# A change to a kernel

A Trainium2 kernel in Tile. Each change is traced through the code before it is run; then its result is given, and at the end why.

## The inputs

From the reference program:

~~~python
D_MODEL = 1024
BATCH = 1
SEQ = 1024
DEPTH = 2
N_MEM = 256
A_HEADS = 4
A_QK_DIM = 64
A_V_DIM = 2 * A_QK_DIM
A_QK_COLS = A_HEADS * 2 * A_QK_DIM
A_WIDTH = A_HEADS * A_V_DIM
POOL_WINDOWS = (2, 4, 8, 16)
POOL_GROUPS = len(POOL_WINDOWS)
POOL_GROUP_DIM = (D_MODEL // 2) // POOL_GROUPS
POOL_WIDTH = POOL_GROUPS * POOL_GROUP_DIM
EVEN_IN = 2 * A_QK_COLS + A_WIDTH + POOL_WIDTH
EVEN_MIX = A_WIDTH + POOL_WIDTH
CONV_WIDTH = 3
CONV_DIM = D_MODEL
X_HEADS = 4
X_HEAD_DIM = D_MODEL // X_HEADS
D_FF = 4 * D_MODEL
REL_BUCKETS = 32
REL_MAX_EXACT = REL_BUCKETS // 2
REL_MAX_DIST = 128
Q_BLOCK = 128
N_EVEN = (DEPTH + 1) // 2
N_ODD = DEPTH // 2
EPS = 1e-6
kernel_name = "hybrid_diffattn_pool_shortconv_trunk"
_drawn_inputs = setup_inputs
def setup_inputs(seed: int = 0) -> dict:
    key = jax.random.key(seed)
    ks = iter(jax.random.split(key, 32))
    f32 = jnp.float32
    def nrm(shape, scale):
        return jax.random.normal(next(ks), shape, f32) * scale
    def gain(shape):
        return 1.0 + nrm(shape, 0.02)
    return {
        "x": nrm((BATCH, SEQ, D_MODEL), 1.0),
        "mem": nrm((BATCH, N_MEM, D_MODEL), 1.0),
        "rel_bias": nrm((REL_BUCKETS, A_HEADS), 0.5),
        "mem_norm_g": gain((D_MODEL,)),
        "norm_mix_g": gain((DEPTH, D_MODEL)),
        "norm_xattn_g": gain((DEPTH, D_MODEL)),
        "norm_mlp_g": gain((DEPTH, D_MODEL)),
        "final_norm_g": gain((D_MODEL,)),
        "ab_w_in": nrm((N_EVEN, D_MODEL, EVEN_IN), D_MODEL ** -0.5),
        "ab_w_out": nrm((N_EVEN, EVEN_MIX, D_MODEL), EVEN_MIX ** -0.5),
        "lambda_q1": nrm((N_EVEN, A_QK_DIM), 0.1),
        "lambda_k1": nrm((N_EVEN, A_QK_DIM), 0.1),
        "lambda_q2": nrm((N_EVEN, A_QK_DIM), 0.1),
        "lambda_k2": nrm((N_EVEN, A_QK_DIM), 0.1),
        "subln_g": gain((N_EVEN, A_V_DIM)),
        "pool_w": nrm((N_EVEN, POOL_GROUPS, POOL_GROUP_DIM, POOL_GROUP_DIM), POOL_GROUP_DIM ** -0.5),
        "pool_scale": 1.0 + nrm((N_EVEN, POOL_WIDTH), 0.1),
        "conv_w_in": nrm((N_ODD, D_MODEL, 3 * CONV_DIM), D_MODEL ** -0.5),
        "conv_w": nrm((N_ODD, CONV_WIDTH, CONV_DIM), CONV_WIDTH ** -0.5),
        "conv_w_out": nrm((N_ODD, CONV_DIM, D_MODEL), CONV_DIM ** -0.5),
        "xattn_wq": nrm((DEPTH, D_MODEL, D_MODEL), D_MODEL ** -0.5),
        "xattn_wkv": nrm((DEPTH, D_MODEL, 2 * D_MODEL), D_MODEL ** -0.5),
        "xattn_wo": nrm((DEPTH, D_MODEL, D_MODEL), D_MODEL ** -0.5),
        "mlp_w1": nrm((DEPTH, D_MODEL, D_FF), D_MODEL ** -0.5),
        "mlp_w2": nrm((DEPTH, D_FF, D_MODEL), D_FF ** -0.5),
    }
def setup_inputs(seed=0):
    import zlib
    import numpy as np
    out = dict(_drawn_inputs(seed))
    spreads = {}
    factors = {'mem_norm_g': 8.0,
     'norm_xattn_g': 8.0,
     'final_norm_g': 8.275,
     'lambda_q1': 8.0,
     'subln_g': 4.846,
     'norm_mlp_g': 2.817}
    for name, (base, spread) in spreads.items():
        noise = np.random.default_rng([zlib.crc32(name.encode()), seed]).standard_normal(out[name].shape)
        drawn = base * np.exp(spread * noise) if base else spread * noise
        out[name] = __import__('jax').numpy.asarray(drawn.astype(out[name].dtype))
    for name, factor in factors.items():
        out[name] = (out[name] * factor).astype(out[name].dtype)
    return out
~~~

## The kernel

This version passes the check below. Parts that the changes do not touch are left out, as marked.

~~~python
import math
from contextlib import ExitStack
import numpy as np
import concourse.bass as bass
import concourse.tile as tile
from concourse import mybir
from concourse._compat import with_exitstack
from concourse.masks import make_identity
F32 = mybir.dt.float32
F32R = mybir.dt.float32r
AF = mybir.ActivationFunctionType
ALU = mybir.AluOpType
AX = mybir.AxisListType
P = 128
D = 1024
S = 1024
KT = D // P
M = 256
H = 512
EPS = 1e-6
NEG = -1.0e30
LAMBDA_INIT = 0.8 - 0.6 * math.exp(0.0)
NSLOT = 44
WR = 4
RATE = 1.9
YGAP = 6
GROUPS = (3, 2, 1, 0)
IN_ORDER = {mybir.EngineType.PE, mybir.EngineType.Activation, mybir.EngineType.DVE}
G_MIX, G_X, G_MLP, G_FIN, G_MEM = (0, 8), (16, 24), (32, 40), 48, 56
C_CONV, C_PSC, C_SUB = 64, 88, 92
NVEC = 93
@with_exitstack
def hybrid_trunk(ctx: ExitStack, tc: tile.TileContext, xT, memT, vecs, lams, rel, onehot, negrow, invcnt,
                 w_qk0, w_in, w_out, pool_w, conv_in, conv_out, wq, wkv, wo, w1, w2, out):
    nc = tc.nc
    cp = ctx.enter_context(tc.tile_pool(name="cp", bufs=1))
    sb = ctx.enter_context(tc.tile_pool(name="sb", bufs=1))
    small = ctx.enter_context(tc.tile_pool(name="small", bufs=8))
    pp = ctx.enter_context(tc.tile_pool(name="pp", bufs=2, space=bass.MemoryType.PSUM))
    dp = ctx.enter_context(tc.tile_pool(name="dp", bufs=1, space=bass.MemoryType.DRAM))
    def slot(name, dt=F32, shape=(P, S)):
        return sb.tile(list(shape), dt, tag="A", bufs=NSLOT, name=name)
    def pair(name, shape=(P, S)):
        return slot(f"{name}h", F32R, shape), slot(f"{name}l", F32R, shape)
    def psg(name, shape=(P, S)):
        return pp.tile(list(shape), F32, tag="g", bufs=2, name=name)
    def psb(name, shape=(P, H), tag="b"):
        return pp.tile(list(shape), F32, tag=tag, bufs=2, name=name)
    def f32(t):
        return t.bitcast(F32)
    def half(h):
        return slice(h * H, (h + 1) * H)
    def cut(hi, lo, src, scale=None):
        if scale is None:
            nc.scalar.activation(hi, src, AF.Copy)
            nc.vector.tensor_sub(lo, src, f32(hi))
        else:
            nc.scalar.activation(hi, src, AF.Copy, scale=scale)
            nc.vector.scalar_tensor_tensor(lo, src, scale, f32(hi), op0=ALU.mult, op1=ALU.subtract)
    FLAT = (P, KT, P)
    order = [(FLAT, w_in[8])]
    for h in range(1, 4):
        order.append((FLAT, w_in[12 + GROUPS[h - 1]]))
        order += [(FLAT, w_in[4 * i + h]) for i in range(3)]
    order.append((FLAT, w_in[12 + GROUPS[3]]))
    for l in range(2):
        order += [((P, 2, H), wkv[l, c, kp]) for c in range(4) for kp in range(4)]
    order += [(FLAT, w_out[n]) for n in range(KT)]
    for l in range(2):
        if l == 1:
            for j in range(KT):
                order += [(FLAT, conv_in[i * KT + j]) for i in (1, 2, 0)]
            order += [(FLAT, conv_out[n]) for n in range(KT)]
        order += [(FLAT, wq[l, 2 * p], wq[l, 2 * p + 1]) for p in range(KT // 2)]
        order += [(FLAT, wo[l, n]) for n in range(KT)]
        order += [(FLAT, w1[l, 2 * p], w1[l, 2 * p + 1]) for p in range(4 * KT // 2)]
        order += [(FLAT, w2[l, c, 2 * p], w2[l, c, 2 * p + 1]) for c in range(4) for p in range(KT // 2)]
    tails = {len(order) - 1}
    raws, cuts = {}, []
    state = dict(loaded=0, held=0, group=0, unit=0, used=0)
    def w_load():
        while state["loaded"] < len(order):
            shape, *srcs = order[state["loaded"]]
            if state["held"] + len(srcs) > WR:
                return
            u = state["loaded"]
            raws[u] = []
            for i, src in enumerate(srcs):
                raw = sb.tile(list(shape), F32, tag="wr", bufs=WR, name=f"wr{u}_{i}")
                nc.sync.dma_start(raw, src)
                raws[u].append(raw)
            state["held"] += len(srcs)
            state["loaded"] += 1
    def w_cut():
        u, g = state["unit"], state["group"]
        if u >= len(order):
            return
        shape = list(order[u][0])
        raw = raws[u]
        hi = sb.tile(shape, F32R, tag="wh", bufs=2, name=f"wh{u}_{g}")
        lo = sb.tile(shape, F32R, tag="wl", bufs=2, name=f"wl{u}_{g}")
        done = False
        if len(raw) == 1:
            cut(hi, lo, raw[0])
            done = True
        else:
            a, b = raw[0], raw[1]
            if g == 0 and u in tails:
                t = sb.tile(shape, F32, tag="wt", bufs=1, name=f"wt{u}")
                raw.append(t)
                nc.vector.tensor_add(t[:, 4:], b[:, :4], b[:, 4:])
                nc.vector.tensor_sub(t[:, :4], b[:, :4], a[:, :4])
                nc.vector.tensor_sub(b[:, :4], a[:, :4], t[:, 4:])
                cut(hi, lo, a)
                nc.vector.tensor_add(a[:, 4:], a[:, 4:], b[:, :4])
            elif u in tails:
                if g < 3:
                    cut(hi, lo, raw[g])
                else:
                    cut(hi[:, :4], lo[:, :4], a[:, 4:])
                    done = True
            elif g == 0:
                t = sb.tile(shape, F32, tag="wt", bufs=1, name=f"wt{u}")
                raw.append(t)
                nc.vector.tensor_add(t[:, 4:], b[:, :4], b[:, 4:])
                nc.vector.tensor_sub(t[:, :4], a[:, :4], t[:, 4:])
                cut(hi, lo, a)
                nc.vector.tensor_sub(a[:, :4], b[:, :4], a[:, :4])
                nc.vector.tensor_add(a[:, 4:], a[:, 4:], t[:, :4])
            elif g == 1:
                cut(hi, lo, raw[2])
            elif g == 2:
                cut(hi, lo, a)
            else:
                cut(hi[:, :4], lo[:, :4], b[:, 4:])
                done = True
        cuts.append((hi, lo))
        state["group"] += 1
        if done:
            state["held"] -= min(len(raw), 2)
            state["unit"] += 1
            state["group"] = 0
            w_load()
    def w_next():
        while len(cuts) < state["used"] + 2 and state["unit"] < len(order):
            w_cut()
        state["used"] += 1
        return cuts[state["used"] - 1]
    class Act:
        def __init__(self):
            self.t = {}
        def part(self, k, i, h):
            return self.t[k][i][:, half(h)]
    class Halves(Act):
        def put(self, name, k, src):
            t = [slot(f"{name}{k}_{h}", F32R) for h in range(2)]
            self.t[k] = t
            for h in range(2):
                cut(t[h][:, :H], t[h][:, H:], src[:, half(h)])
        def part(self, k, i, h):
            return self.t[k][h][:, i * H : (i + 1) * H]
    def steps(outs, w, act, k, ks=KT):
        hi, lo = w
        for wt, i in ((hi, 0), (hi, 1), (lo, 0)):
            for h, ps in outs:
                nc.tensor.matmul(ps, wt[:, k, :], act.part(k, i, h),
                                 start=(k == 0 and wt is hi and i == 0), stop=(k == ks - 1 and wt is lo))
    def gemm(act, name, hooks=None):
        w = w_next()
        ps = psg(name)
        for k in range(KT):
            if hooks and k in hooks:
                hooks[k]()
            steps([(h, ps[:, half(h)]) for h in range(2)], w, act, k)
        return ps
    def gemm_halves(act, name, evac):
        w = w_next()
        for h in range(2):
            ps = psb(f"{name}_{h}", tag="f")
            for k in range(KT):
                steps([(h, ps)], w, act, k)
                yield
            evac(ps, h)
    SPLIT = ((0, 0, 0, True), (0, 1, 1, True), (1, 0, 0, False), (1, 1, 2, True), (2, 0, 0, False), (2, 1, 2, False),
             (3, 0, 0, False))
    ADDS = ([(0, 0)], [(0, 0)], [(0, 1)], [(1, 1)], [(1, 1)], [(0, 1)], [(1, 0)])
    TAIL = ((0, 0, 0, True), (0, 1, 1, True), (1, 0, 0, False), (3, 0, 1, True), (2, 0, 0, False), (1, 1, 2, True),
            (2, 1, 0, True))
    TAIL_ADDS = ([(0, 0)], [(0, 0)], [(0, 1)], [(1, 0)], [(1, 0), (1, 1)], [(1, 1), (0, 1)], [(0, 1)])
    class Split:
        def __init__(self, name):
            self.name, self.g = name, {}
        def group(self, g, j, raw):
            nm = f"{self.name}_{g}_{j}"
            if g < 3:
                self.g[g, j] = pair(nm)
                cut(*self.g[g, j], raw)
            else:
                t = slot(nm, F32R)
                self.g[g, j] = t[:, :H], t[:, H:]
                cut(*self.g[g, j], raw)
        def part(self, g, s, j, i):
            return self.g[g, j][i][:, s * H : (s + 1) * H]
    def combine(r0, r1, t, t4):
        nc.vector.tensor_sub(t[:, H:], r1[:, :H], r0[:, :H])
        nc.vector.tensor_sub(t[:, :H], t[:, H:], r1[:, H:])
        nc.vector.tensor_sub(r1[:, :H], r1[:, :H], r1[:, H:])
        nc.vector.tensor_add(t4, r0[:, H:], t[:, :H])
    def split_gemm(act, name, evac, hooks=None, first=False, tail=False):
# ... lines 210 to 213 left out
        def steps_of(i, ks):
            g, s, b, new = (TAIL if tail else SPLIT)[i]
            w = ws[i // 2]
            for j in ks:
                for n, (a, c) in enumerate(((0, 0), (0, 1), (1, 0))):
                    nc.tensor.matmul(banks[b], w[a][:, 4 * (i % 2) + j, :], act.part(g, s, j, c),
                                     start=(new and j == 0 and n == 0), stop=(j == nk - 1 and n == 2),
                                     skip_group_check=True)
        def out(i):
            with tc.high_priority():
                for n, h in (TAIL_ADDS if tail else ADDS)[i]:
                    evac(n, h, banks[(TAIL if tail else SPLIT)[i][2]], (n, h) not in seen)
                    seen.add((n, h))
        for i in range(7):
            if i % 2 == 0:
                ws.append(w_next())
            for fn in (hooks or {}).get(i, ()):
                fn()
            if first and i < 4:
                if i % 2 == 1:
                    early, late = ((0, 1), (0, 1)) if i == 1 else ((3, 2), (2, 3))
# ... lines 235 to 242 left out
    def merged(*hooks):
        return {i: [f for h in hooks for f in h.get(i, ())] for i in range(7)}
    class Norm:
        def __init__(self, name, d=D):
            self.name, self.d, self.acc, self.rps = name, d, {}, {}
            self.ms = small.tile([P, KT], F32, tag="ms", name=f"{name}_ms")
            self.rcol = small.tile([P, KT], F32, tag="rcol", name=f"{name}_rcol")
            self.rbc = None
        def add(self, src, h=None):
            cs = slice(0, S) if h is None else half(h)
            if None not in self.acc:
                self.acc[None] = slot(f"{self.name}_acc")
                nc.scalar.activation(self.acc[None], src, AF.Square)
            else:
                acc, sq = self.acc[None], slot(f"{self.name}_sq")
                nc.scalar.activation(sq[:, cs], src, AF.Square)
                nc.vector.tensor_add(acc[:, cs], acc[:, cs], sq[:, cs])
        def stage1(self, halves=(0, 1)):
            for h in halves:
                acc = self.acc[None]
                ps = psb(f"{self.name}_n{h}", (P, 4, P))
                for i in range(4):
                    c = (4 * h + i) * P
                    nc.tensor.transpose(ps[:, i, :], acc[:, c : c + P], ident)
                nc.vector.tensor_reduce(self.ms[:, 4 * h : 4 * h + 4], ps, axis=AX.X, op=ALU.add)
            cs = slice(4 * halves[0], 4 * halves[-1] + 4)
            nc.vector.tensor_scalar(self.ms[:, cs], self.ms[:, cs], 1.0 / self.d, EPS, op0=ALU.mult, op1=ALU.add)
            nc.gpsimd.tensor_tensor(self.rcol[:, cs], self.ms[:, cs], mhalf[:, cs], op=ALU.pow)
        def stage2(self, halves=(0, 1)):
            if self.rbc is None:
                self.rbc = slot(f"{self.name}_rbc")
            for h in halves:
                ps = psb(f"{self.name}_b{h}", (P, 4, P))
                for i in range(4):
                    j = 4 * h + i
                    nc.tensor.transpose(ps[:, i, :], self.rcol[:, j : j + 1].to_broadcast([P, P]), ident)
                self.rps[h] = ps.rearrange("p a b -> p (a b)")
                nc.scalar.activation(self.rbc[:, half(h)], self.rps[h], AF.Copy)
    ident = cp.tile([P, P], F32, name="ident")
    make_identity(nc, ident)
    mhalf = cp.tile([P, KT], F32, name="mhalf")
    nc.gpsimd.memset(mhalf, -0.5)
    vec = cp.tile([P, NVEC], F32, name="vec")
    warm = cp.tile([P, KT], F32, name="warm")
    nc.scalar.activation(warm, mhalf, AF.Exp)
    def col(c):
        return vec[:, c : c + 1]
    toep = cp.tile([P, 4, 256], F32, name="toep")
    def bias_tile(h):
        bps = psb(f"bps{h}")
        brow = slot(f"brow{h}")
        nc.tensor.matmul(bps[:, :384], relt[:, h : h + 1].to_broadcast([P, P]), oneh[:, :384],
                         start=True, stop=True)
        nc.vector.tensor_add(brow[:, :384], bps[:, :384], oneh[:, 512:896])
        scr = dp.tile([P, 383], F32, name=f"scr{h}")
        nc.sync.dma_start(scr, brow[:, :383])
        sv = scr[:]
        nc.sync.dma_start(toep[:, h, :],
                          bass.AP(tensor=sv.tensor, offset=sv.offset + 127, ap=[[382, P], [1, 256]]))
    X = Act()
# ... lines 303 to 307 left out
    relt = cp.tile([P, 4], F32, name="relt")
    oneh = slot("oneh")
    lt = cp.tile([P, 4, 64], F32, name="lt")
    icnt = cp.tile([P, 4, 16], F32, name="icnt")
# ... lines 312 to 330 left out
    for k in range(KT):
        X.t[k] = pair(f"X{k}")
        wk = [w0p[k // 4][i][:, k % 4, :] for i in range(2)]
        cut(*wk, w0[k // 4][:, k % 4, :])
        for cs in ([half(0), half(1)] if k == 0 else [slice(0, S)]):
            cut(X.t[k][0][:, cs], X.t[k][1][:, cs], xs[k][:, cs], col(G_MIX[0] + k))
        n0.add(xs[k])
        for j in range(2):
            for a, i in ((0, 0), (0, 1), (1, 0)):
                for h in range(2):
                    nc.tensor.matmul(qk_ps[j][:, half(h)], wk[a][:, j * P : (j + 1) * P], X.part(k, i, h),
                                     start=(k == 0 and a == 0 and i == 0), stop=(k == KT - 1 and a > 0))
        if k >= KT - 2:
            w_cut()
    lp = cp.tile([P, 2, 64], F32, name="lp")
    nc.vector.tensor_mul(lp, lt[:, 0:4:2, :], lt[:, 1:4:2, :])
    ls = cp.tile([P, 2], F32, name="ls")
    nc.vector.tensor_reduce(ls, lp, axis=AX.X, op=ALU.add)
    nc.scalar.activation(ls, ls, AF.Exp)
    nlam = cp.tile([P, 1], F32, name="nlam")
    nc.vector.tensor_sub(nlam, ls[:, 1:2], ls[:, 0:1])
    nc.vector.tensor_scalar_add(nlam, nlam, -LAMBDA_INIT)
    sub_g = cp.tile([P, 1], F32, name="sub_g")
    nc.vector.tensor_scalar_mul(sub_g, col(C_SUB), 1.0 - LAMBDA_INIT)
    def scaled_half(ps, h, scale):
        t = slot("e")[:, :H]
        if scale:
            nc.vector.scalar_tensor_tensor(t, ps, scale, n0.rbc[:, half(h)], op0=ALU.mult, op1=ALU.mult)
        else:
            nc.vector.tensor_mul(t, ps, n0.rbc[:, half(h)])
        return t
    def cut_half(t2, h, t):
        cut(t2[0][:, half(h)], t2[1][:, half(h)], t)
    def q_evac(t2, scale):
        return lambda ps, h: cut_half(t2, h, scaled_half(ps, h, scale))
    def v_evac(t2):
        def run(ps, h):
            t = scaled_half(ps, h, None)
            ps2 = psb("vt", (P, 4, P))
            for i in range(4):
                nc.tensor.transpose(ps2[:, i, :], t[:, i * P : (i + 1) * P], ident)
            cut(t2[0][:, 4 * h : 4 * h + 4, :], t2[1][:, 4 * h : 4 * h + 4, :], ps2)
        return run
    def heads(h):
        return pair(f"q{h}"), pair(f"k{h}"), pair(f"v{h}", (P, KT, P))
    def evacs(qkv):
        return q_evac(qkv[0], 0.125), q_evac(qkv[1], None), v_evac(qkv[2])
    qkv = {0: heads(0)}
    def fill_v0():
        n0.stage1()
        ready, scaled = [], []
        v0 = gemm_halves(X, "v0", lambda ps, h: ready.append((ps, h)))
        for i, _ in enumerate(v0):
            if 1 <= i < 5:
                bias_tile(i - 1)
            if i == 7:
                n0.stage2()
        for h in range(2):
            for j in range(2):
                scaled.append((qkv[0][j], h, scaled_half(qk_ps[j][:, half(h)], h, 0.125 if j == 0 else None)))
                if len(scaled) == 2:
                    cut_half(*scaled.pop(0))
        cut_half(*scaled.pop(0))
        for e in ready:
            v_evac(qkv[0][2])(*e)
    def fill_qkv(h):
        qkv[h] = heads(h)
        for i, ev in enumerate(evacs(qkv[h])):
            yield from gemm_halves(X, f"qkv{h}_{i}", ev)
    fill_v0()
    first.__exit__(None, None, None)
    pw = pair("pw", (P, 4, P))
    cut(*pw, ps_raw)
    y_t, wait = {}, []
    def soon(n, fn):
        wait.append([n, fn])
    def tock():
        for e in list(wait):
            e[0] -= 1
            if e[0] <= 0:
                wait.remove(e)
                e[1]()
    def fill_u(g):
        w = 2 << g
        nm = f"u{g}"
        u = slot(f"{nm}_u")
        def ev(ps, h):
            nc.vector.tensor_mul(u[:, half(h)], ps, n0.rbc[:, half(h)])
        yield from gemm_halves(X, nm, ev)
        cur = {0: u}
        pc = {}
        def level(lvl):
            sh = 1 << lvl
            nxt = slot(f"{nm}_s{lvl}")
            nc.vector.tensor_add(nxt[:, sh:], cur[lvl][:, sh:], cur[lvl][:, : S - sh])
            nc.scalar.activation(nxt[:, :sh], cur[lvl][:, :sh], AF.Copy)
            cur[lvl + 1] = nxt
        def window():
            c, pl = cur[g + 1], slot(f"{nm}_p")
            nc.vector.tensor_mul(c[:, : w - 1], c[:, : w - 1], icnt[:, g, : w - 1])
            nc.vector.scalar_tensor_tensor(pl, c, 1.0 / w, u, op0=ALU.mult, op1=ALU.subtract)
            pc[0], pc[1] = pair(f"{nm}_p")
            cut(pc[0], pc[1], pl)
            soon(8, tail)
        def tail():
            y = slot(f"y{g}")
            y_t[g] = y
            for h in range(2):
                ps2 = psb(f"{nm}_ps2_{h}")
                for n, (a, b) in enumerate(((0, 0), (0, 1), (1, 0))):
                    nc.tensor.matmul(ps2, pw[a][:, g, :], pc[b][:, half(h)], start=(n == 0), stop=(n == 2))
                nc.scalar.activation(y[:, half(h)], ps2, AF.Copy, scale=col(C_PSC + g))
        for lvl in range(g + 1):
            soon(4 + 6 * lvl, lambda lvl=lvl: level(lvl))
        soon(4 + 6 * (g + 1), window)
    o_t = {}
    def attention():
        units = [(h, qi) for h in range(4) for qi in range(KT)]
        st = {}
        def qk(u):
            h, qi = units[u]
            q, k, _ = qkv[h]
            L = (qi + 1) * P
            nm = f"s{h}_{qi}"
            st[u] = dict(negm=small.tile([P, 2], F32, tag="negm", name=f"{nm}_negm"),
                         den=small.tile([P, 2], F32, tag="den", name=f"{nm}_den"),
# ... lines 457 to 460 left out
            c0 = 0
            while c0 < L:
                c1 = c0 + min(max(L - c0, 256), 512)
                for n, (a, b) in enumerate(((0, 0), (0, 1), (1, 0))):
                    for m in range(2):
                        rows = slice(64 * m, 64 * m + 64)
# ... lines 467 to 469 left out
        def soft(u, m):
            h, qi = units[u]
            L = (qi + 1) * P
            s = st[u]
            ps = s["ps", m]
            lo_c = max(L - 256, 0)
            nc.vector.tensor_add(ps[:, lo_c:L], ps[:, lo_c:L], toep[:, h, 256 - (L - lo_c) :])
            nc.vector.tensor_reduce(s["negm"][:, m : m + 1], ps[:, :L], axis=AX.X, op=ALU.max, negate=True)
            nc.scalar.activation(s["pr"][m][:, :L], ps[:, :L], AF.Exp, bias=s["negm"][:, m : m + 1],
                                 accum_out=s["den"][:, m : m + 1])
        def mix(u):
            h, qi = units[u]
            L = (qi + 1) * P
            s = st[u]
            pr = s["pr"]
            rden = small.tile([P, 2], F32, tag="rden", name=f"rden{u}")
            nc.vector.reciprocal(rden, s["den"])
            nc.vector.tensor_mul(rden[:, 1:2], rden[:, 1:2], nlam)
            nc.scalar.activation(pr[0][:, :L], pr[0][:, :L], AF.Copy, scale=rden[:, 0:1])
            nc.vector.scalar_tensor_tensor(pr[0][:, :L], pr[1][:, :L], rden[:, 1:2], pr[0][:, :L],
                                           op0=ALU.mult, op1=ALU.add)
        at = {}
        def turn(u):
            h, qi = units[u]
            p, j = qi // 2, qi % 2
            cs = slice(j * P, (j + 1) * P)
            if j == 0:
                at[h, p] = [pair(f"at{h}_{p}_{g}", (P, 4, 256)) for g in range(p // 2 + 1)]
            a = at[h, p]
            for g in range(len(a)):
                n = min(4, qi + 1 - 4 * g)
                if n <= 0:
                    continue
                tp = psb(f"tp{u}_{g}", (P, 4, P))
                for i in range(n):
                    ki = 4 * g + i
                    nc.tensor.transpose(tp[:, i, :], st[u]["pr"][0][:, ki * P : (ki + 1) * P], ident)
                cut(a[g][0][:, :n, cs], a[g][1][:, :n, cs], tp[:, :n, :])
            if j == 0:
                kz = qi + 1
                for i in range(2):
                    nc.gpsimd.memset(f32(a[kz // 4][i][:, kz % 4, cs]), 0.0)
            del st[u]
        def pv(h, p):
            if p == 0:
                o_t[h] = slot(f"o{h}")
            a, v = at.pop((h, p)), qkv[h][2]
            po = psb(f"po{h}_{p}")
            last = 2 * p + 1
            for ki in range(last + 1):
                for n, (i, j) in enumerate(((0, 0), (0, 1), (1, 0))):
                    nc.tensor.matmul(po[:, :256], v[i][:, ki, :], a[ki // 4][j][:, ki % 4, :],
                                     start=(ki == 0 and n == 0), stop=(ki == last and n == 2))
            nc.scalar.activation(o_t[h][:, p * 256 : (p + 1) * 256], po[:, :256], AF.Copy)
        pend = []
        def later(n, fn):
            pend.append([n, fn])
        def tick():
            for e in list(pend):
                e[0] -= 1
                if e[0] <= 0:
                    pend.remove(e)
                    e[1]()
        def sub_ln(h):
            sn = Norm(f"sub{h}", P)
            sn.add(o_t[h])
            def fin():
                sn.stage2()
                nc.vector.scalar_tensor_tensor(o_t[h], o_t[h], sub_g, sn.rbc, op0=ALU.mult, op1=ALU.mult)
            def mid():
                sn.stage1()
                later(2, fin)
            later(1, mid)
        def pv_last(h):
            pv(h, 3)
            sub_ln(h)
        def cost(u):
            return 1.0 + 5.0 * (units[u][1] + 1) / KT
        qk(0)
        yield 0, cost(0) / 3
        soft(0, 0)
        soft(0, 1)
        yield 0, cost(0) / 3
        for u in range(len(units)):
            h, qi = units[u]
            nx = u + 1 < len(units)
            yield u, cost(u) / 3
            if nx:
                qk(u + 1)
            mix(u)
            tick()
            yield u, cost(u) / 3
            if nx:
                soft(u + 1, 0)
            turn(u)
            if nx:
                soft(u + 1, 1)
            if qi % 2 == 1:
                later(1, (lambda h=h: pv_last(h)) if qi == 7 else (lambda h=h, p=qi // 2: pv(h, p)))
            yield u, cost(u) / 3
        while pend:
            yield len(units), 2.0
            tick()
    mem = {}
    def mem_load():
        mem["raw"] = [slot(f"mem{i}", F32, (P, 4, M)) for i in range(2)]
        for i in range(2):
            nc.sync.dma_start(mem["raw"][i], memT[i])
    def mem_parts():
        mh = mem["raw"]
        acc = slot("macc", F32, (P, 2, M))
        x = [pair(f"mem{i}", (P, 4, M)) for i in range(2)]
        mem["x"] = [x[0][0], x[1][0]], [x[0][1], x[1][1]]
        def squares(i):
            msq = slot(f"msq{i}", F32, (P, 4, M))
            nc.scalar.activation(msq, mh[i], AF.Square)
            nc.vector.tensor_reduce(acc[:, i, :], msq.rearrange("p k m -> p m k"), axis=AX.X, op=ALU.add)
        def parts(k):
            i, kk = k // 4, k % 4
            cut(x[i][0][:, kk, :], x[i][1][:, kk, :], mh[i][:, kk, :], col(G_MEM + k))
        def rms():
            nc.vector.tensor_add(acc[:, 0, :], acc[:, 0, :], acc[:, 1, :])
            ps = psb("mnps", (P, 4, P))
            for i in range(2):
                nc.tensor.transpose(ps[:, i, :], acc[:, 0, i * P : (i + 1) * P], ident)
            ms = small.tile([P, KT], F32, tag="ms", name="mms")
            nc.vector.tensor_reduce(ms[:, :2], ps[:, :2, :], axis=AX.X, op=ALU.add)
            nc.vector.tensor_scalar(ms[:, :2], ms[:, :2], 1.0 / D, EPS, op0=ALU.mult, op1=ALU.add)
            mem["r"] = cp.tile([P, 2], F32, name="rm")
            nc.gpsimd.tensor_tensor(mem["r"], ms[:, :2], mhalf[:, :2], op=ALU.pow)
        for k in range(KT):
            soon(4 + k, lambda k=k: parts(k))
        for i in range(2):
            soon(13 + 2 * i, lambda i=i: squares(i))
        soon(18, rms)
    kvd = {}
    def fill_kv(l):
        pend = []
        for c in range(4):
            nm = f"kv{l}_{c}"
            ps = [psb(f"{nm}_ps{mt}", tag="f") for mt in range(2)]
            for kp in range(4):
                w = w_next()
                for kk in range(2):
                    k = 2 * kp + kk
                    for mt in range(2):
                        for n, (i, j) in enumerate(((0, 0), (0, 1), (1, 0))):
                            nc.tensor.matmul(ps[mt], mem["x"][i][k // 4][:, k % 4, mt * P : (mt + 1) * P],
                                             w[j][:, kk, :],
                                             start=(k == 0 and n == 0), stop=(k == KT - 1 and n == 2))
                        yield
                if kp == 0:
                    for fn in pend:
                        fn()
                    pend = []
            d = dp.tile([P, S], F32, name=f"{nm}_d")
            kvd[l, c] = d
            t = slot(f"{nm}_t", F32, (P, 2, H))
            for mt in range(2):
                nc.scalar.activation(t[:, mt, :], ps[mt], AF.Copy, scale=mem["r"][:, mt : mt + 1])
            if c < 2:
                def fin(nm=nm, t=t, d=d):
                    t2 = slot(f"{nm}_t2", F32, (P, 4, M))
                    for jj in range(2):
                        tp = psb(f"{nm}_tp{jj}", (P, 2, M))
                        for j in range(2):
                            for mt in range(2):
                                nc.tensor.transpose(tp[:, j, mt * P : (mt + 1) * P],
                                                    t[:, mt, (2 * jj + j) * P : (2 * jj + j + 1) * P], ident)
                        nc.scalar.activation(t2[:, 2 * jj : 2 * jj + 2, :], tp, AF.Copy)
                    nc.scalar.dma_start(d, t2.rearrange("p a b -> p (a b)"))
                pend.append(fin)
            else:
                nc.scalar.dma_start(d, t.rearrange("p a b -> p (a b)"))
    def chain():
        for h in range(1, 4):
            yield from fill_u(GROUPS[h - 1])
            if h == 3:
                mem_load()
            yield from fill_qkv(h)
        mem_parts()
        yield from fill_u(GROUPS[3])
        yield from fill_kv(0)
    fill = chain()
    done = 0
    def run_fill(n):
        nonlocal done
        for _ in range(n):
            if next(fill, "end") == "end":
                return False
            tock()
            done += 1
        return True
    per_head = 4 * 2 * KT
    credit = 0.0
    for u, w in attention():
        if u % KT == KT - 1 and u // KT < 3:
            run_fill(max(0, (u // KT + 1) * per_head - done))
        credit += w * RATE
        n = int(credit)
        credit -= n
        run_fill(n)
    while run_fill(1):
        pass
    while wait:
        tock()
    Y = Halves()
    for i, _ in enumerate(fill_kv(1)):
        if i % YGAP == 0 and i // YGAP < KT:
            k = (0, 1, 2, 4, 5, 6, 7, 3)[i // YGAP]
            Y.put("Y", k, o_t[k] if k < 4 else y_t[k - 4])
    hd = {n: xT[n] for n in range(KT)}
    def h_load(n, name):
        t = slot(f"{name}h{n}")
        nc.sync.dma_start(t, hd[n])
        return t
    def h_store(n, t, name):
        hd[n] = dp.tile([P, S], F32, name=f"{name}hd{n}")
        nc.scalar.dma_start(hd[n], t)
    def operand(nx, n, t, g_col, name):
        nx.t[n] = pair(f"{name}_x{n}")
        cut(*nx.t[n], t, col(g_col + n))
    def residual(act, g_col, name, split=False):
        nx, nn = (Split(f"{name}_x") if split else Act()), Norm(name)
        ahead = [h_load(0, name), h_load(1, name)]
        r = [None, None]
        for n in range(KT):
            t = ahead.pop(0)
            if n + 2 < KT:
                ahead.append(h_load(n + 2, name))
            if split and n % 2 == 0:
                r = [slot(f"{name}_r{n}_{h}") for h in range(2)]
            j = n // 2
            def scaled(h):
                nc.scalar.activation(r[h][:, half(n % 2)], t[:, half(h)], AF.Copy, scale=col(g_col + n))
            if split and n == KT - 1:
                w, ps = w_next(), psg(f"{name}_{n}")
                for h in range(2):
                    for k in range(KT):
                        steps([(h, ps[:, half(h)])], w, act, k)
                    nc.vector.tensor_add(t[:, half(h)], t[:, half(h)], ps[:, half(h)])
                    scaled(h)
                    if h == 0:
                        nx.group(0, j, r[0])
                        nn.add(t[:, half(h)], h)
                    else:
                        w_cut()
            else:
                ps = gemm(act, f"{name}_{n}")
                nc.vector.tensor_add(t, t, ps)
                if split:
                    for h in range(2):
                        scaled(h)
                    if n % 2 == 1:
                        nx.group(0, j, r[0])
                else:
                    operand(nx, n, t, g_col, name)
                nn.add(t)
            if split and n % 2 == 1:
                tt, t4 = (slot(f"{name}_t{i}_{j}") for i in range(2))
                combine(r[0], r[1], tt, t4[:, :H])
                nx.group(1, j, tt)
                if n < KT - 1:
                    nx.group(2, j, r[1])
                    nx.group(3, j, t4[:, :H])
            if split and n == KT - 1:
                nx.late = {2: [lambda: nx.group(2, j, r[1])], 3: [lambda: nn.add(t[:, half(1)], 1)],
                           4: [lambda: nx.group(3, j, t4[:, :H]), lambda: h_store(n, t, name)]}
            else:
                h_store(n, t, name)
        return nx, nn
    X, nrm = residual(Y, G_X[0], "X1", split=True)
    def cross(l, X, nrm, g_next, name):
        kvp = {}
        def kv_get(c):
            for cc, sh in ((c, (P, 4, M)), (2 + c, (P, 2, H))):
                t = slot(f"{name}kv{cc}", F32, sh)
                nc.sync.dma_start(t.rearrange("p a b -> p (a b)"), kvd[l, cc])
                kvp[cc] = pair(f"{name}kv{cc}", sh)
                nc.scalar.activation(kvp[cc][0], t, AF.Copy)
                nc.vector.tensor_sub(kvp[cc][1], t, f32(kvp[cc][0]))
        rc = small.tile([P, KT], F32, tag="rc16", name=f"{name}_rc16")
        Q = Act()
        def query(p, hooks):
            r = [slot(f"{name}q{p}_r{n}") for n in range(2)]
            for n in range(2):
                Q.t[2 * p + n] = pair(f"{name}q{2 * p + n}")
            def evac(n, h, ps, new):
                q, d = [x[:, half(h)] for x in Q.t[2 * p + n]], r[n][:, half(h)]
                if (n, h) == (1, 0):
                    cut(*q, ps)
                elif new:
                    nc.scalar.activation(d, ps, AF.Copy)
                else:
                    nc.vector.tensor_add(d, d, ps)
                    if (n, h) == (1, 1):
                        cut(*q, d)
                    elif h == 1:
                        cut(*Q.t[2 * p], r[0])
            split_gemm(X, f"{name}q{p}", evac, hooks, first=(p == 0))
        def divide():
            nc.vector.tensor_scalar_mul(rc, nrm.rcol, 1.0 / 16.0)
        units = [(h, th) for h in range(4) for th in range(2)]
        st, O = {}, {}
        class OA:
            def part(self, k, i, h):
                return O[k // 2, h][i][:, k % 2, :]
        def score(u):
            h, th = units[u]
            nm = f"{name}s{u}"
            Kp = kvp[h // 2]
            ps = psg(nm, (P, 4, M))
            for i in range(4):
                ti = 4 * th + i
                for d in range(2):
                    for n, (a, b) in enumerate(((0, 0), (0, 1), (1, 0))):
                        nc.tensor.matmul(ps[:, i, :], Q.t[2 * h + d][a][:, ti * P : (ti + 1) * P],
                                         Kp[b][:, 2 * (h % 2) + d, :],
                                         start=(d == 0 and n == 0), stop=(d == 1 and n == 2))
            mx = small.tile([P, 4], F32, tag="mx", name=f"{nm}_mx")
            nc.vector.tensor_reduce(mx, ps, axis=AX.X, op=ALU.max, negate=True)
            nc.vector.tensor_mul(mx, mx, rc[:, 4 * th : 4 * th + 4])
            den = small.tile([P, 4], F32, tag="den4", name=f"{nm}_den")
            pr = slot(f"{nm}_p", F32, (P, 4, M))
            for i in range(4):
                nc.scalar.activation(pr[:, i, :], ps[:, i, :], AF.Exp, bias=mx[:, i : i + 1],
                                     scale=rc[:, 4 * th + i : 4 * th + i + 1], accum_out=den[:, i : i + 1])
            st[u] = pr, den
        def norm_p(u):
            pr, den = st[u]
            rd = small.tile([P, 4], F32, tag="rd4", name=f"{name}rd{u}")
            nc.vector.reciprocal(rd, den)
            for i in range(4):
                nc.vector.tensor_scalar_mul(pr[:, i, :], pr[:, i, :], rd[:, i : i + 1])
        def turn(u):
            pr, _ = st[u]
            pt = pair(f"{name}pt{u}", (P, 2, H))
            for mb in range(2):
                tp = psb(f"{name}tp{u}_{mb}")
                for i in range(4):
                    nc.tensor.transpose(tp[:, i * P : (i + 1) * P], pr[:, i, mb * P : (mb + 1) * P], ident)
                cut(pt[0][:, mb, :], pt[1][:, mb, :], tp)
            st[u] = pt
        def pv(u):
            h, th = units[u]
            pt, Vp = st.pop(u), kvp[2 + h // 2]
            O[h, th] = pair(f"{name}o{u}", (P, 2, H))
            for d in range(2):
                po = psb(f"{name}po{u}_{d}", tag="f")
                c0 = (h % 2) * 256 + d * P
                for mb in range(2):
                    for n, (i, j) in enumerate(((0, 0), (0, 1), (1, 0))):
                        nc.tensor.matmul(po, Vp[i][:, mb, c0 : c0 + P], pt[j][:, mb, :],
                                         start=(mb == 0 and n == 0), stop=(mb == 1 and n == 2))
                cut(O[h, th][0][:, d, :], O[h, th][1][:, d, :], po)
        n = len(units)
        for p, hooks in enumerate((merged(X.late, {5: [nrm.stage1]}), {1: [divide]}, {},
                                   {2: [lambda: kv_get(0)], 4: [lambda: kv_get(1)], 6: [lambda: score(0)]})):
            query(p, hooks)
        norm_p(0)
# ... lines 830 to 839 left out
    def with_norm(nrm):
        return [{5: nrm.stage1}, {1: nrm.stage2}]
    def mlp(l, X, nrm, g_next, name):
        gd = {}
        b0 = lambda: nrm.rbc[:, :H].unsqueeze(1).to_broadcast([P, 2, H])
        b1 = lambda: nrm.rbc[:, H:].unsqueeze(1).to_broadcast([P, 2, H])
        def squares(t, b):
            v = t.rearrange("p (a b) -> p a b", a=2)
            nc.vector.scalar_tensor_tensor(v, v, 0.0, b(), op0=ALU.max, op1=ALU.mult)
            nc.scalar.activation(t, t, AF.Square)
        def up(p, hooks):
            nm = f"{name}a{p}"
            r = [slot(f"{nm}_r{h}") for h in range(2)]
            def evac(n, h, ps, new):
                d = r[h][:, n * H : (n + 1) * H]
                if new and (n, h) != (1, 0):
                    nc.scalar.activation(d, ps, AF.Copy)
                elif new:
                    nc.vector.tensor_copy(d, ps)
                else:
                    nc.vector.tensor_add(d, d, ps)
            split_gemm(X, nm, evac, hooks, first=(p == 0))
            x = []
            def sums():
                x.extend(slot(f"{nm}_t{i}") for i in range(2))
                combine(r[0], r[1], x[0], x[1][:, :H])
            def store():
                gd[p] = [dp.tile([P, S if g < 3 else H], F32, name=f"{nm}_d{g}") for g in range(4)]
                for d, t in zip(gd[p], (r[0], x[0], r[1], x[1][:, :H])):
                    nc.scalar.dma_start(d, t)
            return {1: [lambda: squares(r[1], b1)], 2: [lambda: squares(r[0], b0)], 3: [sums], 5: [store]}
        A = [Split(f"{name}A{c}") for c in range(4)]
        raw = {}
        def fetch(c, g, js=range(KT // 2)):
            def run():
                for j in js:
                    t = slot(f"{name}f{c}_{g}_{j}")
                    raw[c, g, j] = t if g < 3 else t[:, :H]
                    nc.sync.dma_start(raw[c, g, j], gd[4 * c + j][g])
            return run
        def ready(c, g, js=range(KT // 2)):
            def run():
                for j in js:
                    A[c].group(g, j, raw.pop((c, g, j)))
            return run
        def prepare(c, left):
            if left == 3:
                return {1: [fetch(c, 0, (0, 1))], 4: [ready(c, 0, (0,))], 5: [ready(c, 0, (1,))]}
            if left == 2:
                return {1: [fetch(c, 0, (2, 3))], 4: [ready(c, 0, (2,))], 5: [ready(c, 0, (3,))]}
            if left == 1:
                return {2: [fetch(c, 1)], 4: [fetch(c, 2)], 5: [ready(c, 1, (0,))], 6: [ready(c, 1, (1, 2)), fetch(c, 3)]}
            return {0: [ready(c, 1, (3,))], 1: [ready(c, 2, (0,))], 2: [ready(c, 2, (1, 2))],
                    3: [ready(c, 2, (3,))], 4: [ready(c, 3)]} if left == 0 else {}
# ... lines 894 to 900 left out
        nx, nn = Act(), Norm(f"{name}b")
        fin = g_next is None
        for c in range(4):
            for p in range(KT // 2):
                t, ahead = ahead, []
                tail = fin and c == 3 and p == KT // 2 - 1
                def look():
                    q = (c, p + 1) if p < KT // 2 - 1 else (c + 1, 0)
                    if q[0] < 4:
                        ahead.extend(h_load(2 * q[1] + i, f"{name}b{q[0]}") for i in range(2))
                def squares_of(n, h):
                    return lambda: nn.add(t[n][:, half(h)], h)
                def evac(n, h, ps, new):
                    d = t[n][:, half(h)]
                    nc.vector.tensor_add(d, d, ps)
                todo = [rest, {1: [look]}]
                if p == 0:
                    todo.append(prepare(c, 0))
                elif c < 3:
                    todo.append(prepare(c + 1, KT // 2 - p))
                if c == 0 and p < 2:
                    todo.append(late[p])
                if tail:
                    todo.append({3: [squares_of(0, 0)], 5: [squares_of(1, 0)], 6: [squares_of(1, 1), lambda: nn.stage1((0,))]})
                split_gemm(A[c], f"{name}b{c}_{p}", evac, merged(*todo), tail=tail)
                def keep(t=t, p=p, c=c):
                    for i in range(2):
                        h_store(2 * p + i, t[i], f"{name}b{c}")
                def done(i, t=t, p=p):
                    def run():
                        n = 2 * p + i
                        if fin:
                            hd[n] = t[i]
                        else:
                            operand(nx, n, t[i], g_next, f"{name}b")
                        nn.add(t[i])
                    return run
# ... lines 938 to 943 left out
                else:
                    rest = {1: [done(0)], 2: [done(1)], 4: [] if fin else [keep]}
        for fns in merged(rest).values():
            for fn in fns:
                fn()
        return nx, nn
    def conv_mixer(X, nrm, g_next, name):
        hooks = with_norm(nrm)
        Y = Halves()
        for j in range(KT):
            nm = f"{name}{j}"
            psc = gemm(X, f"{nm}c", hooks.pop(0) if hooks else None)
            cg, z = slot(f"{nm}_cg"), slot(f"{nm}_z")
            if nrm.rbc is not None:
                nc.vector.tensor_mul(cg, psc, nrm.rbc)
            psx = gemm(X, f"{nm}x", hooks.pop(0) if hooks else None)
            if j == 0:
                nc.vector.tensor_mul(cg, psc, nrm.rbc)
# ... lines 962 to 977 left out
    X, nrm = cross(1, X, nrm, G_MLP[1], "c1")
    _, fn = mlp(1, X, nrm, None, "m1")
    SHARED = (4, 5)
    def scaled_out(k, h):
        f = hd[k][:, half(h)]
        if k in SHARED:
            nc.gpsimd.tensor_mul(f, f, fn.rbc[:, half(h)])
        else:
            nc.vector.scalar_tensor_tensor(f, f, col(G_FIN + k), fn.rps[h], op0=ALU.mult, op1=ALU.mult)
        (nc.sync if k % 2 else nc.scalar).dma_start(out[k][:, half(h)], f)
    for k in SHARED:
        nc.scalar.activation(hd[k], hd[k], AF.Copy, scale=col(G_FIN + k))
    fn.stage2((0,))
    for k in (4, 0, 1, 2):
        scaled_out(k, 0)
    fn.stage1((1,))
    for k in (3, 6, 7, 5):
        scaled_out(k, 0)
    fn.stage2((1,))
    for k in (4, 0, 1, 2, 5, 3, 6, 7):
        scaled_out(k, 1)
def _layout(inp):
    a = {n: np.asarray(v) for n, v in inp.items()}
    def tiles(w):
        k, n = w.shape[-2:]
        v = w.reshape(w.shape[:-2] + (k // P, P, n // P, P))
        return np.moveaxis(v, (-2, -3, -4), (-4, -3, -2))
    def cols(v):
        return v.reshape(-1, P).T
# ... lines 1007 to 1030 left out
    g["w_qk0"] = np.concatenate([a["ab_w_in"][0][:, i * H : i * H + P] for i in range(2)], axis=1).reshape(KT, P, 256)
    g["w_in"] = tiles(a["ab_w_in"][0])
    g["w_out"] = tiles(a["ab_w_out"][0])
    g["pool_w"] = a["pool_w"][0].transpose(1, 0, 2)
    g["conv_in"] = tiles(a["conv_w_in"][0])
    g["conv_out"] = tiles(a["conv_w_out"][0])
    g["wkv"] = a["xattn_wkv"].reshape(2, 4, 2, P, 4, H).transpose(0, 4, 1, 3, 2, 5)
    g["wo"] = tiles(a["xattn_wo"])
    halves = [0, 2, 4, 6, 1, 3, 5, 7]
    g["wq"] = tiles(a["xattn_wq"])[..., halves, :]
    g["w1"] = tiles(a["mlp_w1"])[..., halves, :]
    g["w2"] = tiles(a["mlp_w2"].reshape(2, 4, D, D))[..., halves, :]
    names = ("xT memT vecs lams rel onehot negrow invcnt w_qk0 w_in w_out pool_w conv_in conv_out "
             "wq wkv wo w1 w2").split()
    return {n: np.ascontiguousarray(g[n]) for n in names}
def kernel(**inputs):
    import concourse.bacc as _bacc
    from concourse.bass_utils import run_bass_kernel_spmd as _run
    nc = _bacc.Bacc("TRN2", target_bir_lowering=False, num_devices=1, dynamic_dma_scratch_size=1024)
    arrays, args = {}, []
    for name, a in _layout(inputs).items():
        arrays[f"in_{name}_dram"] = a
        args.append(nc.dram_tensor(f"in_{name}_dram", a.shape, mybir.dt.from_np(a.dtype), kind="ExternalInput").ap())
    args.append(nc.dram_tensor("out_0_dram", (KT, P, S), F32, kind="ExternalOutput").ap())
# ... lines 1055 to 1060 left out
~~~

## The check

Each version is built for the chip and then run in the instruction-level simulator with its race detector on. The run must end, and the outputs must be finite and agree with the reference within bounds. A version can fail by a data race, a semaphore race, a deadlock, NaN or inf, wrong values, a read of memory that it has not written, or a refusal by the build. The simulator fills memory that was never written with NaN and refuses most reads of bytes that still belong to an earlier tile. Tile gives a tile its slot at its first write; tiles of one tag take their slots in the order in which the code first writes them, while other ready work may be reordered; a deadlock over slots is found when the kernel is built. The race detector takes semaphore waits and drains, with what follows from them, as order. Queue order serves between TensorE's matmuls and transposes, except in the row-tile case below; on another engine it does not order a compute instruction's write after an earlier compute instruction's read, whatever the distance. It also counts as data races, when nothing orders them, two engines on one PSUM bank and 32-partition quadrant, reads included; two matmuls from different row tiles of one tiling mode into one bank and quadrant; and two Pool instructions in which different Q7 cores both read or both write the same 16 partitions, the cores being counted from each operand's start partition. A wait on an engine's compute instruction covers its earlier compute instructions. Most reads of SBUF or PSUM bytes last written under another tensor's name are refused, padding included.

## Change 1, to the kernel above

~~~diff
--- before.py
+++ after.py
@@ -60,11 +60,11 @@
     FLAT = (P, KT, P)
     order = [(FLAT, w_in[8])]
     for h in range(1, 4):
-        order.append((FLAT, w_in[12 + GROUPS[h - 1]]))
         order += [(FLAT, w_in[4 * i + h]) for i in range(3)]
-    order.append((FLAT, w_in[12 + GROUPS[3]]))
-    for l in range(2):
-        order += [((P, 2, H), wkv[l, c, kp]) for c in range(4) for kp in range(4)]
+        order += [((P, 2, H), wkv[0, h - 1, kp]) for kp in range(4)]
+    order += [(FLAT, w_in[12 + g]) for g in GROUPS]
+    order += [((P, 2, H), wkv[0, 3, kp]) for kp in range(4)]
+    order += [((P, 2, H), wkv[1, c, kp]) for c in range(4) for kp in range(4)]
     order += [(FLAT, w_out[n]) for n in range(KT)]
     for l in range(2):
         if l == 1:
@@ -603,9 +603,9 @@
             soon(13 + 2 * i, lambda i=i: squares(i))
         soon(18, rms)
     kvd = {}
-    def fill_kv(l):
-        pend = []
-        for c in range(4):
+    turned = []
+    def fill_kv(l, cs=range(4)):
+        for c in cs:
             nm = f"kv{l}_{c}"
             ps = [psb(f"{nm}_ps{mt}", tag="f") for mt in range(2)]
             for kp in range(4):
@@ -619,9 +619,8 @@
                                              start=(k == 0 and n == 0), stop=(k == KT - 1 and n == 2))
                         yield
                 if kp == 0:
-                    for fn in pend:
-                        fn()
-                    pend = []
+                    while turned:
+                        turned.pop()()
             d = dp.tile([P, S], F32, name=f"{nm}_d")
             kvd[l, c] = d
             t = slot(f"{nm}_t", F32, (P, 2, H))
@@ -638,18 +637,18 @@
                                                     t[:, mt, (2 * jj + j) * P : (2 * jj + j + 1) * P], ident)
                         nc.scalar.activation(t2[:, 2 * jj : 2 * jj + 2, :], tp, AF.Copy)
                     nc.scalar.dma_start(d, t2.rearrange("p a b -> p (a b)"))
-                pend.append(fin)
+                turned.append(fin)
             else:
                 nc.scalar.dma_start(d, t.rearrange("p a b -> p (a b)"))
     def chain():
+        mem_parts()
         for h in range(1, 4):
-            yield from fill_u(GROUPS[h - 1])
-            if h == 3:
-                mem_load()
             yield from fill_qkv(h)
-        mem_parts()
-        yield from fill_u(GROUPS[3])
-        yield from fill_kv(0)
+            yield from fill_kv(0, (h - 1,))
+        for g in GROUPS:
+            yield from fill_u(g)
+        yield from fill_kv(0, (3,))
+    mem_load()
     fill = chain()
     done = 0
     def run_fill(n):
@@ -676,7 +675,7 @@
     Y = Halves()
     for i, _ in enumerate(fill_kv(1)):
         if i % YGAP == 0 and i // YGAP < KT:
-            k = (0, 1, 2, 4, 5, 6, 7, 3)[i // YGAP]
+            k = (0, 1, 2, 7, 6, 5, 4, 3)[i // YGAP]
             Y.put("Y", k, o_t[k] if k < 4 else y_t[k - 4])
     hd = {n: xT[n] for n in range(KT)}
     def h_load(n, name):
~~~

### Trace

1. The diff, hunk by hunk.
- Hunk 1: `order` becomes w_in[8]; per head h three qkv weights plus `wkv[0, h-1, 0..3]`; four pool weights in GROUPS order; `wkv[0, 3]`; `wkv[1]`. Tags wr, wh, wl.
- Hunk 2: `fill_kv` takes `cs`; the local `pend` becomes the shared list `turned`.
- Hunk 3: `turned` is drained at `kp == 0`. PSUM tag b, `t2`, DRAM `d`.
- Hunk 4: `mem_load()` runs before the chain, `mem_parts()` first in it, `fill_kv(0, (h-1,))` after each `fill_qkv(h)`, all `fill_u` late. Tag A (44 slots), `wait`, PSUM tag f.
- Hunk 5: the order of `Y.put` becomes 0,1,2,7,6,5,4,3.

2. Does weight production match consumption? `w_next` calls in order: v0 takes w_in[8]; `fill_qkv(h)` takes three, w_in[h], w_in[4+h], w_in[8+h]; `fill_kv(0,(h-1,))` takes four; `fill_u(g)` for g = 3,2,1,0 takes w_in[15..12]; then four of wkv[0,3] and sixteen of wkv[1]. Both sides give 1+21+4+4+16 = 46, the old count 1+12+1+32 = 46. Shapes alternate between (P,8,128) and (P,2,512), 4096 B each.

3. Yield counts. `gemm_halves` yields 2×8 = 16; `fill_qkv` 48; one `c` of `fill_kv` 4×2×2 = 16. Per head 48+16 = 64 = `per_head = 4 * 2 * KT`. qkv1 covers yields 1-48, kv c0 49-64, qkv2 65-112, c1 113-128, qkv3 129-176, c2 177-192, u3 193-208, u2 209-224, u1 225-240, u0 241-256, c3 257-272. At u=7, `run_fill(64 - done)` precedes `qk(8)`; the last v1 evac is traced when yield 49 is requested, inside 64. Likewise 113 ≤ 128 and 177 ≤ 192.

4. Is mem written before its first read? `mem_load()` precedes `chain()`, so `mem["raw"]` exists in `mem_parts`. `parts(k)` fires at tock 4+k ≤ 11, `squares` at 13 and 15, `rms` at 18. The first matmul on `mem["x"]` comes at yield 49, `mem["r"]` is read after yield 64. Every (i, kk) is cut. `col(G_MEM + k)` reads `vec`, already read by the X cuts.

5. `turned`. fin(c0) is queued on resuming after yield 64 and runs at `kp == 0` of c1, after yield 116. fin(c1) runs after yield 180. c2 and c3 store directly. In `fill_kv(1)` fin(c0) and fin(c1) run during c1 and c2. The defaults `nm=nm, t=t, d=d` bind each closure. All eight `kvd` tiles are stored before `kv_get`; the list never holds more than one entry.

6. PSUM tag f, bufs=2. kv c0 writes ps0, ps1 alternately; both are read by the `mem["r"]` copies before the next `gemm_halves` tile is first written. fin uses two tag b tiles, each read by its ScalarE copy before the next is written. No third tile waits on a reader traced later.

7. Pool chain timing. `fill_u(3)` schedules at tock 209: levels at countdowns 4, 10, 16, 22, window 28 (about tock 236), tail 8 later. u0 schedules at 257: level 260, window 266, tail about 273. `while wait: tock()` drains the rest, so `y_t[0..3]` are all set before `Y.put`. `o_t[3]` is finished by `while pend`. The new put order names each k once, last at i = 42 of 64.

8. Tag A slots: a first write needs a free slot, and a slot frees only after its last accessor. X is read by `fill_u(0)`, so its 16 tiles now live to yield 256; `n0.rbc` likewise, 1. `mem["x"]` is 4 tiles, live from tock 4 until `fill_kv(1)`. Base 21, where the old early base was 17 plus the pool tiles.

9. Pacing. Each unit earns 1.9×cost, cost = 1+0.625(qi+1); one head earns 1.9×30.5 = 57.95. Initial yields add 2.06. At u=7's first yield credit totals about 52, forced to 64, plus 4, ending near 75. Head 1 reaches about 122 at u=15, forced to 128, ending near 139. Head 2 through qi=6 adds 46.5, 186, forced to 192, ending near 203. Head 3 adds 58, near 261.

10. Peak in head 0, u=6-7: base 21, qkv0 6, qkv1 6 (complete by 49): 33. `pr` tiles are allocated in left-out lines (457-460); with two slots per unit and two units live, 4 at most, and `mix(u)` ends pr[1]. `at[h,3]` is two pairs, 4; `at[h,2]` is consumed by `pv` at the tick of u=6 before `turn(6)`. o0 1; kv c0 `t` after yield 64, 1. Sum 33+4+4+1+1 = 43, with q0, k0 dead after `qk(7)`. q2's `e`, hi and lo arrive after yield 72, when q0 and k0 are free. Raw mem, `msq`, `macc` are gone by tock 18.

11. Peak in head 1, u=14: done about 112-122. Base 21, qkv1 6, qkv2 6, o0, o1, `t` c0 (held to 116): 36. `at` 4 and `pr` up to 4 give 44, with `t2` a further slot at 116. Refine: cumulative from 75 gives qi0-5 ends at 78, 82, 88, 95, 102, 112; u=14 spans 112-122 in thirds, 115, 118, 122. In the first third pr(14) 2, `at[1,2]` 4 (pv pending): 42. Then `qk(15)`, `mix(14)`, `tick` runs pv(1,2): `at` freed, pr[1] of 14 dead. Second third: fin runs, and with q1, k1 dead after `qk(15)`, 32+1 pr+`t2` = 34, then `t` and `t2` free. `soft(15,0)`, `turn(14)`, `soft(15,1)`: 31+4+3 = 38 at most. Earlier, v2's `e` at 105 and 113 adds one to the 42 of the first third: 43. The count of step 11's opening was an over-estimate.

12. Peak in head 2, u=22: done 139 + 36 = 175 to 186. Base 21, qkv2 6, qkv3 6, o0-o2 3, `t` c1 to 180: 37. First third: pr(22) 2, `at[2,2]` 4: 43; v3's second `e` at 177: 44, written and read in one evac, so it needs only one free slot, and v3 hi/lo exist since 169. At u=21 (166-175): 35 without v3, `at[2,2]` 4; after `soft(22,0)`, `turn(21)` frees pr(21); v3 pair 2, pr(22) 2: 43. The evac at 169 falls in the first third: 35+4+2 pr+e+2 = 44. At the limit, not above. The Norm tiles of `sub_ln(1)` were freed near u=20. `brow`, `oneh`, `xs` are long dead; `pw` is a pair in tag A, read by the pool tails, live throughout: 2 more, missing from step 8. Base is 23, so the peaks read 45 in steps 10 and 11 and 46 here. `ps_raw` is defined in left-out lines.

13. Is the excess a cycle? At u=21, first third: X 16, rbc, mem 4, pw 2, qkv2 6, q3/k3 4, o0-o2 3, `t` c1 1, `at[2,2]` 4 = 41; pr(21) 2 = 43 if `pr` uses `slot`. `e` makes 44, v3 hi needs a 45th while `e` is still to be read by its transposes only: these run first, `e` frees, v3 hi takes it (44), v3 lo needs a 45th. pr[1] of 21 dies in `mix(21)`, traced later but needing no new A slot, so Tile might hoist it. After that: 42 fixed with v3 minus... correction: 41+2 = 43 fixed, plus pr(21)[0] = 44. `soft(22,0)` writes pr(22)[0] before `turn(21)` in code; `turn(21)` needs no new slot (j=1) and can free pr(21). Then pr(22)[0] is 44, pr(22)[1] is 45. Freeing needs pv(2,2), which needs no slot and drops 4. At u=22 `turn(22)` needs 4: with q2, k2 dead after `qk(23)`, 35 fixed, pr(22)[0], pr(23)[0] written earlier = 37, `at` 4 = 41, or 40 if fin(c1), traced at 180, has freed `t`. Each excess resolves only through reordering of slot-free work, never through a true cycle of data.

14. Weighing. Weights, mem tiles, `kvd` and `y_t` are all written before being read; no value changes. The one risk is tag A: program order asks for 45-46 slots around u=21-22 against NSLOT 44, and the `pr` allocation is left out. Step 13 finds a way through each point by later-traced `mix`, `turn` and `pv`, which write no new A tile and which Tile may reorder. A slot deadlock at build is possible, not certain on the printed lines. The riskiest access is the first write of v3's lo tile at yield 169, closed by `mix(21)`'s `scalar_tensor_tensor` releasing `pr[1]`. The forecast is a pass, narrowly, with a slot deadlock as the alternative.

Verdict before the run: it passes the check (chance of passing: 57 in 100).

### Result

The version deadlocked.

~~~text
DeadlockException: Deadlock detected!
Tile s2_6_p1_2305 (needed by I-2351, InstActivation from kernel.py::478) is waiting for a slot of tag 'A' of pool 'sb' (bufs=44); all of that tag's slots are held by X0h_137, X0l_138, X1h_159, X1l_160, X2h_180, X2l_181, X3h_201, X3l_202, X4h_222, X4l_223, X5h_243, X5l_244, X6h_264, X6l_265, X7h_291, X7l_292, at2_2_0h_2254, at2_2_0l_2255, at2_2_1h_2256, at2_2_1l_2257, k2h_1130, k2l_1131, k3h_1831, k3l_1832, kv0_1_t_1826, mem0h_495, mem0l_496, mem1h_497, mem1l_498, n0_rbc_401, o0_648, o1_1377, o2_2078, pwh_474, pwl_475, q2h_1128, q2l_1129, q3h_1829, q3l_1830, s2_6_p0_2304, v2h_1132, v2l_1133, v3 [cut]
Tile kv0_2_ps1_2371 (needed by I-2381, InstMatmult from kernel.py::617) is waiting for a slot of tag 'f' of pool 'pp' (bufs=2); all of that tag's slots are held by kv0_2_ps0_2370, qkv3_2_1_2295.
Tile wh20_0_2447 (needed by I-2449, InstActivation from kernel.py::55) is waiting for a slot of tag 'wh' of pool 'sb' (bufs=2); all of that tag's slots are held by wh18_0_2195, wh19_0_2372.
Tile s2_7_1_2392 (needed by I-2394, InstMatmult from kernel.py::467) is waiting for a slot of tag 'g' of pool 'pp' (bufs=2); all of that tag's slots are held by s2_6_1_2307, s2_7_0_2391.
Tile wr24_0_2451 (needed by I-2452, InstDMACopy from kernel.py::90) is waiting for a slot of tag 'wr' of pool 'sb' (bufs=4); all of that tag's slots are held by wr20_0_1839, wr21_0_2032, wr22_0_2199, wr23_0_2376.
If the tiles on a line above must be live at the same time, raise bufs= for their tag or give some of them another tag.
  line 1054, in kernel: with tile.TileContext(nc) as tc:
~~~

## Trying a fix

Steps 12 and 13 counted this fault but trusted reordering. Tag A's 44 slots include `kv0_1_t_1826`, `pwh_474`, `pwl_475` and four `at2_2` tiles (list cut after v3); `s2_6_p1_2305` is the 45th. `pv(2, 2)` would free four, but its tag b tile follows that of v3's second evac, whose `e` follows `s2_6_p1` in tag A. A repair must save two slots, since `e` makes 46: drain `turned` in `fill_qkv`, pack `pw` into one slot.

~~~diff
--- before.py
+++ after.py
@@ -398,7 +398,10 @@
         for i, ev in enumerate(evacs(qkv[h])):
             yield from gemm_halves(X, f"qkv{h}_{i}", ev)
+            while turned:
+                turned.pop()()
     fill_v0()
     first.__exit__(None, None, None)
-    pw = pair("pw", (P, 4, P))
+    pw_t = slot("pw", F32R, (P, KT, P))
+    pw = pw_t[:, :4, :], pw_t[:, 4:, :]
     cut(*pw, ps_raw)
     y_t, wait = {}, []
~~~

The drains now fall at fill steps 81 and 145, so no kv `t` lives through the peak. At step 177, tag A holds 22 base, 12 qkv, 3 o, 4 `at2_2`, 2 pr and `e`: 44. Head 3 also reaches 44 at steps 234 and 240, where `pw` packed saves the slot again. All values stay the same. The risk is the zero margin, likely two pr slots per unit in left-out lines, and anything else held there. Chance of passing: 80 in 100.

The patched version passed the check.

The run confirms that the drain and the packed `pw` together remove the slot deadlock; it was not run on a chip, and neither of the two edits was tested alone. "A repair must save two slots" holds only if code order may not exceed 44: `mix(22)` writes no new tag A tile and could free a slot for `e`, so one might do. The lines that allocate `pr` are left out, but the message names `s2_6_p0` and `s2_6_p1` as tag A tiles of one unit. The patch cures the fault and keeps the whole change.

## Why change 1 failed

The check's description gives the rule: tiles of one tag are first written in code order. A release therefore helps only if no tile that it, or work it waits for, must write is held up behind the blocked one, directly or through another tag. Before the change, v3 was written sixteen yields later, and `mem["x"]` and every kv `t` came only after head 3's weights were used, so these lines stayed within `NSLOT`.

On a chip. The build stops while the instructions are being ordered, so no program exists and nothing reaches a chip.

The trace in hindsight. Step 13 reached the exact place: "pr(22)[0] is 44, pr(22)[1] is 45". It then closed it with "Freeing needs pv(2,2), which needs no slot and drops 4", which checked tag A only. The printed `po = psb(f"po{h}_{p}")` takes a tag b tile, and steps 3, 9 and 12 had already placed v3's last evac, with its `psb("vt", ...)`, before the tick that runs `pv`. "Never through a true cycle" was false.

Step 6 saw that tag f readers are traced in time, but not that this reader needs a new A slot. Step 14 named v3's lo tile as the riskiest write, yet the tile left waiting was `s2_6_p1`. Its remark that the later `mix`, `turn` and `pv` "write no new A tile" is also wrong for `turn(22)`, which step 13 had counted at four. The patched version lowers the count itself, so it need not lean on such reordering there.

To carry over. When a reordering pushes a tag's live count in code order above `bufs`, check each later-traced releasing instruction, and the work it waits for, for first writes in every tag, PSUM tags included. Follow each of those tags back to see whether an earlier tile there waits on the full tag.
